# A change to a kernel

A Trainium2 kernel in raw Bass. Each change is traced through the code before it is run; then its result is given, and at the end why.

## The inputs

From the reference program:

~~~python
D_MODEL = 1024
BATCH = 1
SEQ = 512
DEPTH = 1
N_META = 16
BLOCK = 128
META_PAD = BLOCK - N_META
RET_HEADS = 4
RET_DK = D_MODEL // 8
RET_DV = D_MODEL // 4
DIFF_HEADS = 8
DIFF_HD = D_MODEL // 16
DIFF_VD = 2 * DIFF_HD
CONV_WIDTH = D_MODEL
CONV_K = 3
N_BRANCH = 3
BRANCH_W = D_MODEL
D_FF = 4 * D_MODEL
EPS = 1e-6
NEG_INF = -1e30
IN_WIDTHS = (RET_HEADS * RET_DK, RET_HEADS * RET_DK, RET_HEADS * RET_DV, RET_HEADS * RET_DV,
             2 * DIFF_HEADS * DIFF_HD, 2 * DIFF_HEADS * DIFF_HD, DIFF_HEADS * DIFF_VD,
             CONV_WIDTH, CONV_WIDTH, CONV_WIDTH, N_BRANCH * D_MODEL)
D_IN = sum(IN_WIDTHS)
GRID_W = 64
CTX_LEN = 256
N_HEADS_NA = 8
HEAD_DIM_NA = 64
WIN_H = 8
WIN_W = 16
NA_QCOLS = 16
NA_KCOLS = 32
N_HEADS_MLA = 8
MLA_Q_RANK = 768
MLA_KV_RANK = 256
MLA_NOPE_DIM = 64
MLA_ROPE_DIM = 32
MLA_V_DIM = 64
D_FF_2 = 2816
ROPE_BASE = 10000.0
RMS_EPS = 1e-6
ATTN_QBLOCK = 128
N_MOD = 9
HALF_STEP = 0.5
NA_WIDTH = N_HEADS_NA * HEAD_DIM_NA
def setup_inputs(seed=0):
    out = dict(first_inputs(seed))
    for name, value in second_inputs(seed + 1).items():
        if name != "x":
            out[name + "_2"] = value
    return out
def setup_inputs(seed=0):
    import zlib
    import numpy as np
    out = dict(_drawn_inputs(seed))
    spreads = {}
    factors = {'diff_subln_w': 7.076,
     'norm2_w': 3.551,
     'final_norm_w': 2.859,
     'norm_g_2': 5.271,
     'b_gate_2': 5.153,
     'g_q_lora_2': 8.0,
     'g_kv_lora_2': 8.0,
     'rpb_2': 8.0}
    for name, (base, spread) in spreads.items():
        noise = np.random.default_rng([zlib.crc32(name.encode()), seed]).standard_normal(out[name].shape)
        drawn = base * np.exp(spread * noise) if base else spread * noise
        out[name] = jnp.asarray(drawn.astype(out[name].dtype))
    for name, factor in factors.items():
        out[name] = (out[name] * factor).astype(out[name].dtype)
    return out
~~~

## The kernel

This version passes the check below. Parts that the changes do not touch are left out, as marked.

~~~python
import math
from contextlib import ExitStack
import numpy as np
import concourse.bass as bass
from concourse import mybir
F32 = mybir.dt.float32
F32R = mybir.dt.float32r
ALU = mybir.AluOpType
ACT = mybir.ActivationFunctionType
AX = mybir.AxisListType.X
P = 128
D = 1024
KC = D // P
SEQ = 512
META = 16
T1 = META + SEQ
CTX = 256
T2 = CTX + SEQ
NT = SEQ // P
EPS = 1e-6
NEG = -1e30
TILES = [(0, META)] + [(META + P * t, P) for t in range(NT)]
RET_H, RET_DK, RET_DV = 4, P, 2 * P
# ... lines 24 to 42 left out
    at = 0
# ... lines 44 to 86 left out
class Count:
    def __init__(self, base, *terms):
        self.base, self.terms = base, terms
    def __add__(self, n):
        return Count(self.base + n, *self.terms)
    @property
    def slot(self):
        return self.base % 2
    def value(self, add=0):
        v = self.base + add
        for reg, step in self.terms:
            v = reg * step + v
        return v
    def turns(self):
        return Count(self.base // 2, *((reg, step // 2) for reg, step in self.terms))
# ... lines 102 to 106 left out
def flat(ap, n):
    names = " ".join(f"d{i}" for i in range(len(ap.shape)))
    return ap.rearrange(f"{names} -> ({names})").rearrange("(r n) -> r n", n=n)
def val(count):
    return count.value() if isinstance(count, Count) else count
# ... lines 112 to 139 left out
G1 = [(0, T1 // 2), (T1 // 2, T1 // 2)]
# ... lines 141 to 143 left out
GM = [(META, SEQ)]
def build(nc, I, out):
    with ExitStack() as ctx:
        def sem(name):
            return ctx.enter_context(nc.semaphore(name))
# ... lines 149 to 151 left out
        def at(name, off, shape, dt=F32):
            return nc.alloc_sbuf_tensor_at(name, [P] + list(shape), dt, offset=base0 + off)
        top = [0]
        def seq(name, shape, dt=F32):
            n = 4 * int(np.prod(shape))
            t = at(name, top[0], shape, dt)
            top[0] += (n + 31) // 32 * 32
            return t
        raw = [seq(f"raw{s}", [KC, P]) for s in range(2)]
        wh = [seq(f"w_hi{s}", [KC, P], F32R) for s in range(2)]
        wl = [seq(f"w_lo{s}", [KC, P], F32R) for s in range(2)]
        const = seq("const", [CONST_N])
        col_a = seq("col_a", [65])
        col_b = seq("col_b", [72])
        col_c = seq("col_c", [72])
        silu_c = seq("silu_c", [KC, 2])
        ada = seq("ada", [72, 2])
# ... lines 169 to 174 stand in the diff
            a, n = _C[name]
            return const[lo:hi, a:a + n]
        ident = cst("ident")
        ones = cst("ones")
        eps_col = cst("eps")
        minus_half = cst("minus_half")
        ACT_B = KC * T1 * 4
        X = at("x1", PH, [KC, T1])
        HH = at("h_hi", PH + ACT_B, [KC, T1], F32R)
        HL = at("h_lo", PH + 2 * ACT_B, [KC, T1], F32R)
        BH = at("branch_hi", PH + 3 * ACT_B, [KC, SEQ], F32R)
        BL = at("branch_lo", PH + 4 * ACT_B, [KC, SEQ], F32R)
        MG = at("merged", PH + 5 * ACT_B, [KC, SEQ])
        SCR = PH + 6 * ACT_B
        tmp = [at(f"tmp{s}", SCR + s * 4 * T1, [T1]) for s in range(2)]
        sqb = [at(f"square{s}", SCR + (2 + s) * 4 * T1, [T1]) for s in range(2)]
        ssq = at("ssq", SCR + 4 * 4 * T1, [T1])
        rstd = at("rstd", SCR + 5 * 4 * T1, [T1])
# ... lines 193 to 199 left out
        ST_W = [T1 - max(q0, META) for q0, _ in TILES]
        ST_AT = [sum(ST_W[:c]) for c in range(5)]
        QT = list(enumerate(TILES))[1:]
# ... lines 203 to 231 left out
        cb = at("conv_b", S1, [SEQ])
        cc = at("conv_c", S1 + 4 * T1, [T1])
        cu = at("conv_u", S1 + 8 * T1, [T1])
        cy = at("conv_y", S1 + 12 * T1, [SEQ])
        sg = at("gate", S1 + 4 * 4 * T1, [SEQ])
# ... lines 237 to 242 stand in the diff
        lam_v = at("lam_v", PH + 3 * ACT_B + 4096 * 5 + 1536, [4, 64])
        lam_p = at("lam_p", PH + 3 * ACT_B + 4096 * 5 + 2560, [2, 64])
        AD = max(SCR_USED + 4 * T1, S1 + 6 * 4 * T1 + 2 * ACT_B)
        araw = [at(f"ada_raw{s}", AD + s * 4096, [2, ADA_W]) for s in range(2)]
# ... lines 247 to 250 left out
        H2H = at("h2_hi", PH + XM, [KC, SEQ], F32R)
        H2L = at("h2_lo", PH + 2 * XM, [KC, SEQ], F32R)
        Y2 = at("y2", PH, [KC, SEQ])
        U2 = PH + 3 * XM
        X2 = at("x2", U2 + 114432, [KC, SEQ])
        UL2 = at("u2_lo", PH + 3 * ACT_B, [KC, SEQ], F32R)
        UH2 = at("u2_hi", PH + 3 * ACT_B + XM, [KC, SEQ], F32R)
# ... lines 258 to 263 left out
        ctxr = [at(f"ctx_rows{t}", PH + 5 * ACT_B + 4096 * t, [D]) for t in range(2)]
        YC = at("ctx_y", PH + 5 * ACT_B, [KC, CTX])
        HCH = at("ctx_h_hi", PH + 5 * ACT_B + XC, [KC, CTX], F32R)
        HCL = at("ctx_h_lo", TOP, [KC, CTX], F32R)
        XCT = at("ctx_x", S1, [KC, CTX])
        UCH = at("ctx_u_hi", PH + 3 * ACT_B, [KC, CTX], F32R)
        UCL = at("ctx_u_lo", PH + 3 * ACT_B + XC, [KC, CTX], F32R)
# ... lines 271 to 326 left out
        NG = [at(f"na_merged{s}", PH + s * XC, [KC, CTX]) for s in range(2)]
        orow = [at(f"out_rows{s}", U2 + s * 4096, [D]) for s in range(2)]
        G = [ps(f"unit_acc{s}", 1024) for s in range(2)]
        A = [ps(f"aux{s}", 1024) for s in range(2)]
        raw_landed = [sem(f"raw_landed{s}") for s in range(4)]
        hi_split = sem("hi_split")
        lo_split = sem("lo_split")
        unit_done = sem("unit_done")
        evicted = [sem(f"evicted{s}") for s in range(2)]
# ... lines 336 to 343 stand in the diff
        lam_in = sem("lam_in")
        xT_done = sem("xT_done")
        xT_out = sem("xT_out")
        cols_done = sem("cols_done")
        cols_out = sem("cols_out")
        cols_act = sem("cols_act")
        lam_dve = sem("lam_dve")
        lam_act = sem("lam_act")
        nrm_sq = sem("nrm_sq")
        nrm_add = sem("nrm_add")
        nrm_sum = sem("nrm_sum")
        nrm_root = sem("nrm_root")
        ap_tmp = sem("ap_tmp")
        ap_hi = sem("ap_hi")
        ap_lo = sem("ap_lo")
# ... lines 359 to 392 left out
                return t[lo:rows, 0:n]
            return t[:, :].rearrange("p (s n) -> p s n", s=2)[lo:rows, :, 0:n]
        def like(ap, geo):
            return ap if len(geo) == 1 else two(ap, geo[0][1])
# ... lines 397 to 402 stand in the diff
        def ctx_slot(v):
            return (v.base - U_CX) % 4
        def ctx_kc(r):
            return 6 if r >= 60 else KC
        def ctx_landed(eng, v):
# ... lines 408 to 433 stand in the diff
                if u.terms:
                    alone(sp, sp_passed)
                sp.dma_start(raw[u.slot][:, 0:kc, 0:n], src.rearrange("(k p) n -> p k n", p=P)).then_inc(
                    raw_landed[u.slot], 16)
            def load_ada(q, group, piece):
                sp.wait_ge(ada_used, val(q + 1))
                if q.terms:
                    alone(sp, sp_passed)
                r = piece % 4 * 2 * P
                sp.dma_start(araw[q.slot][:, :, :],
                             I["w_ada_2"][0, r:r + 2 * P, bass.ds(val(group) * ADA_W, ADA_W)].rearrange(
                                 "(k p) n -> p k n", p=P)).then_inc(ada_landed[q.slot], 16)
            def cols(name, at_, n=P, j=None, r0=0, rn=D):
                w = I[name][0] if j is None else I[name][0, j]
                return w[r0:r0 + rn, bass.ds(at_, n)]
            def ret_cols(h, k):
                c, step = ((W_RQ, P), (W_RK, P), (W_RV, 256), (W_RV + P, 256), (W_RG, 256), (W_RG + P, 256))[k]
# ... lines 451 to 456 stand in the diff
            with sp.Fori(0, RET_H - 1) as h:
                for k in range(2, 6):
                    load(Count(U_RET + k, (h, 6)), ret_cols(h, k), KC, P)
                for k in range(2):
# ... lines 461 to 463 left out
            def load_branch(r):
                with sp.Fori(0, 2) as i:
# ... lines 466 to 471 left out
            with sp.Fori(0, DIFF_H // 2) as i:
                for e in range(2):
                    for k, c in enumerate((W_DQ, W_DK, W_DV)):
                        load(Count(U_DIFF + 3 * e + k, (i, 6)), cols("w_in", i * 256 + (c + e * P)), KC, P)
            load_branch(1)
            with sp.Fori(0, 2) as i:
                for e in range(4):
                    for k, c in enumerate((W_CB, W_CC, W_CX)):
# ... lines 480 to 484 left out
            for t in range(2):
                sp.dma_start(ctxr[t][:, :], I["ctx_2"][0, P * t:P * (t + 1), :]).then_inc(ctx_in, 16)
# ... lines 487 to 506 left out
            def ctx_load(u, src, kc):
                if u.terms or u.base - U_CX >= 4:
                    sp.wait_ge(lo_split, val(u + (-3)))
                elif u.base - U_CX < 2:
                    sp.wait_ge(lo_split, val(u + (-1)))
# ... lines 512 to 514 left out
                sp.dma_start(raw[s][:, 0:kc, :], src.rearrange("(k p) n -> p k n", p=P)).then_inc(raw_landed[s], 16)
# ... lines 516 to 552 left out
            def load_rpb():
                src = I["rpb_2"][0]
# ... lines 555 to 592 left out
            for t in range(NT):
                sp.wait_ge(o_cp, t + 1)
                sp.dma_start(grid[16 * t:16 * t + 16, :, :], orow[t % 2][:, :]).then_inc(o_st[t % 2], 16)
            for s in range(2):
                sp.wait_ge(o_st[s], 32)
        @block.tensor
        def _(pe):
            def tr(dst, src, k=P, k0=0):
                return pe.transpose(dst, src, ident[k0:k0 + k, k0:k0 + k])
            def unit(u, hi, lo, geo, kc=KC, n=P, ready=None, part=None, ws=None):
                w_hi, w_lo = (wh[u.slot], wl[u.slot]) if ws is None else (wh[ws], wl[ws])
                k0, k1 = part or (0, kc)
                if k0 == 0:
                    pe.wait_ge(lo_split, val(u + 1))
                    pe.wait_ge(evicted[u.slot], val(u.turns() + 1))
                s = u.slot
                for k in range(k0, k1):
                    if ready is not None:
                        pe.wait_ge(ready[0], ready[1] + k + 1)
                    for i, (w, x) in enumerate(((w_hi, hi), (w_hi, lo), (w_lo, hi))):
                        for j, (a, m) in enumerate(geo):
                            last = pe.matmul(G[s][0:n, 512 * j:512 * j + m], w[:, k, 0:n], x[:, k, a:a + m],
                                             start=(k == 0 and i == 0), stop=(k == kc - 1 and i == 2))
                if k1 == kc:
                    last.then_inc(unit_done, 1)
            norms = [0]
            def sum_squares(src, geo):
                norms[0] += 1
                pe.wait_ge(nrm_add, NSQ[norms[0]])
                for j, (a, m) in enumerate(geo):
# ... lines 623 to 642 stand in the diff
                for k in (1, 2):
                    unit(u + k, HH, HL, G1)
                for s in range(2):
                    pe.wait_ge(evicted[s], val(u.turns() + 2))
                for c, (q0, n) in enumerate(TILES):
                    if c >= 2:
                        pe.wait_ge(r_st, val(Count(c - 1, (h, 5))))
                    w = ST_W[c]
                    pe.matmul(A[c % 2][0:n, 0:w], rk[:, q0:q0 + n], rq[:, SEQ - w:SEQ],
                              start=True, stop=True).then_inc(r_sc, 1)
                unit(u + 3, HH, HL, G1)
# ... lines 654 to 656 left out
                for half in range(2):
                    for t, (q0, n) in reversed(list(enumerate(TILES))):
                        a = (t - 1) * RET_DV + half * P
                        dst = A[1][0:n, half * P:half * P + P] if t == 0 else A[0][:, a:a + P]
                        last = tr(dst, rvT[half][:, q0:q0 + n])
                last.then_inc(r_vt, 1)
                unit(u + 4, HH, HL, GM)
                pe.wait_ge(r_v, val(Count(1, (h, 1))))
                for t, (q0, n) in reversed(QT):
                    dst = A[0][:, (t - 1) * RET_DV:t * RET_DV]
                    for c in range(t, -1, -1):
                        k0, kn = TILES[c]
                        a = ST_AT[c] + q0 - max(k0, META)
                        last = pe.matmul(dst, rST[0:kn, a:a + n], rV[0:kn, c, :], start=(c == t), stop=(c == 0))
                last.then_inc(r_pv, 1)
                unit(u + 5, HH, HL, GM)
                pe.wait_ge(r_y, val(Count(1, (h, 1))))
                for half in range(2):
                    for t, (q0, n) in reversed(QT):
                        a = P * (t - 1)
                        last = tr(A[half][:, a:a + n], rY[:, t - 1, half * P:half * P + P])
# ... lines 678 to 700 left out
            def diff_head(i, e, more):
# ... lines 702 to 708 left out
                def qk(t):
                    q0, n = TILES[t]
# ... lines 711 to 724 left out
                def transpose_p(t):
                    q0, n = TILES[t]
# ... lines 727 to 733 left out
                    tr(meta_pT(t, n), p[0:n, 0:META], n).then_inc(d_tr, 1)
                def pv(t):
                    q0, n = TILES[t]
# ... lines 737 to 751 left out
                for t, (q0, n) in reversed(list(enumerate(TILES))):
                    dst = A[1][0:n, P:2 * P] if t == 0 else A[1][:, 512 + P * (t - 1):512 + P * t]
# ... lines 754 to 1098 left out
        def _(act):
            for s in range(2):
                act.sem_inc(evicted[s], 1)
            def split(v, kc=KC, back=1):
                act.drain()
                landed(act, v)
                if v.terms or v.base >= 2:
                    act.wait_ge(unit_done, val(v + (-back)))
                act.activation(wh[v.slot][:, 0:kc, :], raw[v.slot][:, 0:kc, :], ACT.Copy).then_inc(hi_split, 1)
# ... lines 1108 to 1110 left out
            nsq, nroot, nap = [0], [0], [0]
            def square(chunk, buf, n):
                if nsq[0] >= 2:
                    act.wait_ge(nrm_add, val(nsq[0] - 1))
                act.activation(buf[nsq[0] % 2][:, 0:n], chunk, ACT.Square).then_inc(nrm_sq, 1)
                nsq[0] += 1
            def square_in_turn(chunk, buf, n, i, e):
                act.wait_ge(nrm_add, val(turn(i, nsq[0] - 1 + e, 2)))
                alone(act, act_passed)
                act.activation(buf[(nsq[0] + e) % 2][:, 0:n].unsqueeze(1), chunk, ACT.Square).then_inc(nrm_sq, 1)
            def root(dst, geo, features):
                nroot[0] += 1
                act.drain()
                act.wait_ge(nrm_sum, nroot[0])
                n0 = geo[0][0]
                n1 = geo[-1][0] + geo[-1][1]
                v = dst[:, n0:n1]
                act.activation(like(v, geo), acc(A[0], geo), ACT.Ln, bias=eps_col, scale=1.0 / features)
                act.drain()
                act.activation(v, v, ACT.Exp, scale=-0.5).then_inc(nrm_root, 1)
            def hi_part(dst, src):
# ... lines 1132 to 1150 stand in the diff
                    done(u + k)
                    geo = G1 if k else GM
                    act.activation(like(dst[:, :], geo), acc(G[k % 2], geo), ACT.Copy).then_inc(evicted[k % 2], 1)
                    split(u + k + 2)
                act.wait_ge(r_vt, val(Count(1, (h, 1))))
                act.activation(rV[:, 1:5, :], A[0][:, :].rearrange("p (t n) -> p t n", t=4), ACT.Copy)
                act.activation(rV[0:META, 0, :], A[1][0:META, 0:RET_DV], ACT.Copy).then_inc(r_v, 1)
                for k in (4, 5):
                    done(u + k)
                    act.activation(rg[k - 4][:, :], acc(G[k % 2], GM), ACT.Silu).then_inc(evicted[k % 2], 1)
                    split(u + k + 2)
                for half in range(2):
                    act.wait_ge(r_tmp, val(Count(half + 1, (h, 2))))
                    act.activation(BH[:, bass.ds(h * 2 + half, 1), :], tmp[half][:, 0:SEQ].unsqueeze(1),
                                   ACT.Copy).then_inc(r_hi, 1)
            def merge(r):
                with act.Fori(0, KC) as n:
# ... lines 1168 to 1170 left out
                    act.activation(sg[:, :], acc(G[u.slot], GM), ACT.Sigmoid).then_inc(evicted[u.slot], 1)
                    split(u + 2)
                    split(u + 3)
                    if r == 2:
                        act.wait_ge(mg_add, val(Count(1, (n, 1))))
                        act.activation(MH[:, bass.ds(n, 1), :], MG[:, bass.ds(n, 1), :], ACT.Copy).then_inc(mg_hi, 1)
            merge(0)
            def diff_project(u, k, e):
                v = u + k
                done(v)
                geo = G1 if k else GM
                act.activation(like((dqs[e], dks[e], dvT)[k][:, :], geo), acc(G[v.slot], geo),
                               ACT.Copy).then_inc(evicted[v.slot], 1)
                split(v + 2)
            def diff_head(i, e, more):
# ... lines 1186 to 1191 left out
                def exps(t):
                    q0, n = TILES[t]
                    act.drain()
                    act.wait_ge(d_log, val(cnt(5 - t)))
                    for m in range(2):
                        p = dL[t % 2][m][0:n, 0:q0 + n]
                        last = act.activation(p, p, ACT.Exp, bias=dnb[0:n, t % 2, m:m + 1], scale=0.125,
                                              accum_out=dsum[0:n, t % 2, m:m + 1])
                    last.then_inc(d_exp, 1)
                def copy_pT(t):
                    q0, n = TILES[t]
# ... lines 1203 to 1205 left out
                    act.activation(dT[t % 2][:, 1:t + 1, :],
                                   A[1][:, 512:512 + P * t].rearrange("p (c n) -> p c n", n=P),
                                   ACT.Copy).then_inc(d_at, 1)
                def out_o(t):
                    q0, n = TILES[t]
# ... lines 1211 to 1213 left out
                    act.activation(dsq[:, :], A[1][:, 256:384], ACT.Square,
                                   accum_out=dss[:, t - 1:t]).then_inc(d_o, 1)
                head = i * 2 + e
                act.drain()
                act.activation(dR[:, :], rel[:, :], ACT.Copy,
                               scale=cst("slope8")[:, bass.ds(head, 1)]).then_inc(d_bias, 1)
# ... lines 1220 to 1223 left out
                act.activation(dV[:, 1:5, :], A[1][:, 512:1024].rearrange("p (c n) -> p c n", n=P),
                               ACT.Copy).then_inc(d_v, 1)
# ... lines 1226 to 1239 left out
                act.activation(BH[:, bass.ds(head, 1), :], A[0][:, 0:SEQ].unsqueeze(1), ACT.Copy,
                               scale=small[:, 0:1]).then_inc(d_hi, 1)
# ... lines 1242 to 1251 left out
            with act.Fori(0, KC // 2) as i:
                for e in range(2):
                    u = Count(U_CONV + 3 * e, (i, 6))
                    for k, dst in enumerate((cb, cc)):
# ... lines 1256 to 1258 left out
                        act.activation(like(dst[:, :], geo), acc(G[s], geo), ACT.Copy).then_inc(evicted[s], 1)
# ... lines 1260 to 1262 left out
                    act.activation(BH[:, bass.ds(i * 2 + e, 1), :], cy[:, :].unsqueeze(1), ACT.Copy).then_inc(c_hi, 1)
# ... lines 1264 to 1272 left out
            def ff_up(part):
                with act.Fori(0, 4) as i:
                    for e in range(2):
                        u = count(U_FF + e, (part, 16), (i, 2))
                        done(u)
                        act.activation(sqb[0][:, 0:SEQ], acc(G[u.slot], GM), ACT.Relu).then_inc(ff_r, 1)
                        split(u + 2)
                        act.wait_ge(evicted[u.slot], val(u.turns() + 2))
                        act.activation(BH[:, bass.ds(i * 2 + e, 1), :], sqb[1][:, 0:SEQ].unsqueeze(1),
                                       ACT.Copy).then_inc(ff_hi, 1)
# ... lines 1283 to 1287 left out
            for n in range(KC):
                u = Count(U_FF + 16 * (FF1 // D - 1) + n)
                done(u)
                act.activation(sqb[0][:, 0:SEQ], acc(G[u.slot], GM), ACT.Relu).then_inc(ff_r, 1)
                split(u + 2)
                act.wait_ge(evicted[u.slot], val(u.turns() + 2))
                act.activation(BH[:, n, :], sqb[1][:, 0:SEQ], ACT.Copy).then_inc(ff_hi, 1)
# ... lines 1295 to 1301 left out
            def modulate_chunk(i, shift, e, c, t, hi):
                act.wait_ge(ap_tmp, nap[0] + 1)
# ... lines 1304 to 1314 left out
            def ctx_split(v):
# ... lines 1316 to 1320 left out
                act.activation(wh[s][:, 0:kc, :], raw[s][:, 0:kc, :], ACT.Copy).then_inc(hi_split, 1)
# ... lines 1322 to 1326 left out
            def ctx_up(u, n):
                done(u)
                act.activation(tmc[0][:, :], acc(G[u.slot], GC), ACT.Silu).then_inc(evicted[u.slot], 1)
# ... lines 1330 to 1332 left out
                act.activation(UCH[:, n, :], tmc[1][:, :], ACT.Copy).then_inc(ff_hi, 1)
# ... lines 1334 to 1357 left out
            def squares2(src, ready):
                act.drain()
                act.wait_ge(ap_lo, nap[0])
# ... lines 1361 to 1363 left out
            def swiglu(base, f0, final, chores=None):
                def up(u, n):
                    done(u)
                    act.activation(tm2[0][:, 0:SEQ], acc(G[u.slot], GS), ACT.Silu).then_inc(
# ... lines 1368 to 1371 left out
                    act.activation(UH2[:, bass.ds(n, 1), :], tm2[1][:, 0:SEQ].unsqueeze(1),
                                   ACT.Copy).then_inc(ff_hi, 1)
                act.wait_ge(ap_lo, nap[0])
# ... lines 1375 to 1409 left out
            def na_ctx(k):
# ... lines 1411 to 1413 left out
                dst = kct[:, k, :] if k < 4 else vct[:, k - 4, :] if k < 8 else ckvc[:, k - 8, :] if k < 10 \
                    else mkr[0:QK, 0:CTX]
                act.activation(dst, acc(G[v.slot], GC, rows), ACT.Copy).then_inc(evicted[v.slot], 1)
# ... lines 1417 to 1432 left out
            def na_project(u, k, p):
                v = u + k
                dst = (nqs[p], nks[p], nvT)[k]
                done(v)
                act.activation(dst[:, 0:SEQ], acc(G[v.slot], GS), ACT.Copy).then_inc(evicted[v.slot], 1)
                split(v + 2)
            def low_rank_project(k):
                v = Count(U_LORA + k)
                done(v)
                if k < 2:
                    act.activation(ckvT[:, k, CTX:T2], acc(G[v.slot], GS), ACT.Copy).then_inc(evicted[v.slot], 1)
                    act.activation(ckvT[:, k, 0:CTX], ckvc[:, k, :], ACT.Copy)
                else:
                    act.activation(mkr[0:QK, CTX:T2], acc(G[v.slot], GS, QK), ACT.Copy).then_inc(evicted[v.slot], 1)
                    act.drain().then_inc(k_kr, 1)
                split(v + 2)
            def na_pair(i, p, last_pair):
# ... lines 1450 to 1454 left out
                for s in range(8):
# ... lines 1456 to 1458 left out
                    act.activation(nP[b][:, 0:256], nP[b][:, 0:256], ACT.Exp, bias=nst[:, b, 3:4], scale=0.125,
                                   accum_out=nst[:, b, 4:5])
                    act.activation(nP[b][:, 256:512], A[0][:, 512 * b + 256:512 * b + 512], ACT.Exp,
                                   bias=nst[:, b, 3:4], scale=0.125, accum_out=nst[:, b, 5:6]).then_inc(n_exp, 1)
# ... lines 1463 to 1470 left out
            for c in range(4):
                act.wait_ge(n_ot, c + 1)
                act.activation(NA_OH[:, c, :], A[c % 2][:, 0:SEQ], ACT.Copy).then_inc(n_hi, 1)
# ... lines 1474 to 1481 left out
            for k in range(6):
                u = Count(U_LORA + 3 + k)
                done(u)
                act.activation(cqT[:, k, :], acc(G[u.slot], GS), ACT.Copy).then_inc(evicted[u.slot], 1)
                split(u + 2)
                if k == 0:
                    act.wait_ge(ap_lo, nap[0])
# ... lines 1489 to 1492 left out
            def mla_q(u, e, kc):
                done(u)
                act.activation(mqs[e][0:QK, :], acc(G[u.slot], GS, QK), ACT.Copy).then_inc(evicted[u.slot], 1)
                split(u + 2, kc)
            def mla_kv(u, e, kc):
# ... lines 1498 to 1500 left out
                act.activation(two(mvT[:, :], T2 // 2)[NOPE:P], acc(G[s], G2, P, NOPE), ACT.Copy).then_inc(evicted[s], 1)
                split(u + 2, kc)
            def mla_head(i, e, more):
# ... lines 1504 to 1506 left out
                def exps(t):
# ... lines 1508 to 1510 left out
                    act.activation(mP[b][:, :], A[0][:, 0:T2], ACT.Exp, bias=mst[:, b, 1:2], scale=QK ** -0.5,
                                   accum_out=mst[:, b, 2:3]).then_inc(k_exp, 1)
                exps(0)
                for t in range(NT):
# ... lines 1515 to 1517 left out
                    act.activation(mT[t % 2][:, 0:4, :], A[1][:, 0:512].rearrange("p (c n) -> p c n", n=P),
                                   ACT.Copy).then_inc(k_at, 1)
# ... lines 1520 to 1527 left out
                act.activation(sgn[:, :], acc(G[una.slot], GS), ACT.Sigmoid,
                               bias=col_b[:, bass.ds(i * 2 + (48 + e), 1)]).then_inc(evicted[una.slot], 1)
# ... lines 1530 to 1538 left out
            for c in range(4):
                act.wait_ge(k_ot, c + 1)
                act.activation(ML_OH[:, c, :], A[c % 2][:, 0:SEQ], ACT.Copy).then_inc(k_hi, 1)
            def mla_merge(u, n, kc):
                split(u + 2)
                done(u)
                act.activation(sgl[:, :], acc(G[u.slot], GS), ACT.Sigmoid,
                               bias=col_b[:, bass.ds(n + (48 + KC), 1)]).then_inc(evicted[u.slot], 1)
                split(u + 3, kc)
                act.wait_ge(mg_add, val(turn(n, KC + 1, 1)))
                act.activation(MH2[:, bass.ds(n, 1), :], tm2[0][:, 0:SEQ].unsqueeze(1), ACT.Copy).then_inc(mg_hi, 1)
# ... lines 1550 to 1552 left out
            with act.Fori(0, 4) as i:
                for e in range(2):
                    u = Count(U_OUT2 + e, (i, 2))
                    done(u)
                    act.activation(Y2[:, bass.ds(i * 2 + e, 1), :], acc(G[u.slot], GS).unsqueeze(1),
                                   ACT.Copy).then_inc(evicted[u.slot], 1)
# ... lines 1559 to 1562 left out
            root(rs2, GS, D)
            squares2(X2, lambda c: act.wait_ge(x2_out, 2 * KC + c + 1))
            root(rs2, GS, D)
# ... lines 1566 to 1568 left out
            root(rs2, GS, D)
        @block.gpsimd
        def _(pool):
            pool.wait_ge(const_in, 16)
# ... lines 1573 to 1577 left out
                pool.tensor_tensor(dpow[:, :], dss2[:, :], minus_half[:, 0:NT], ALU.pow).then_inc(d_pow, 1)
            pool.wait_ge(ctx_out, KC)
            pool.memset(YC[:, :, :], 0.0).then_inc(y_zero, 1)
            pool.wait_ge(x2_out, KC)
            pool.memset(Y2[:, :, :], 0.0).then_inc(y_zero, 1)
            pool.memset(rpbT[:, :, :], 0.0).then_inc(rpb_zero, 1)
            for c in range(KC):
                pool.drain()
                pool.wait_ge(nrm_sq, 8 * KC + c + 1)
                if c == 0:
                    pool.tensor_copy(ss2[:, 0:SEQ], tm2[0][:, 0:SEQ]).then_inc(nrm_add, 1)
                else:
                    pool.tensor_tensor(ss2[:, 0:SEQ], ss2[:, 0:SEQ], tm2[c % 2][:, 0:SEQ], ALU.add).then_inc(nrm_add, 1)
            pool.wait_ge(n_tab, 1)
            for e in range(2):
                pool.tensor_copy(nBs[e][:, :, :], nB[:, :, e, :]).then_inc(n_bias, 1)
            with pool.Fori(0, NA_H // 2 - 1) as p:
# ... lines 1595 to 1601 left out
        def _(dve):
            def split(v, kc=KC):
                dve.wait_ge(hi_split, val(v + 1))
                s = v.slot
                dve.tensor_tensor(wl[s][:, 0:kc, :], raw[s][:, 0:kc, :], wh[s][:, 0:kc, :].bitcast(F32),
                                  ALU.subtract).then_inc(lo_split, 1)
# ... lines 1608 to 1610 left out
            nsq, nroot, nap = [0], [0], [0]
            def add_square(dst, buf, n, first):
                b = buf[nsq[0] % 2][:, 0:n]
                nsq[0] += 1
                dve.drain()
                dve.wait_ge(nrm_sq, nsq[0])
                if first:
                    dve.tensor_copy(dst, b).then_inc(nrm_add, 1)
                else:
                    dve.tensor_tensor(dst, dst, b, ALU.add).then_inc(nrm_add, 1)
            def add_in_turn(dst, buf, n, i, e):
                dve.drain()
                dve.wait_ge(nrm_sq, val(turn(i, nsq[0] + 1 + e, 2)))
                dve.tensor_tensor(dst, dst, buf[(nsq[0] + e) % 2][:, 0:n], ALU.add).then_inc(nrm_add, 1)
            def rooted():
                nroot[0] += 1
                dve.drain()
                dve.wait_ge(nrm_root, nroot[0])
            def scaled(chunks, bufs, hi, lo, scale):
                n0 = nap[0]
                def low(c):
                    dve.wait_ge(ap_hi, n0 + c + 1)
                    dve.tensor_tensor(lo(c), bufs(c), hi(c).bitcast(F32), ALU.subtract).then_inc(ap_lo, 1)
                for c in range(chunks):
                    if c >= 2:
                        dve.drain()
                    scale(c, bufs(c)).then_inc(ap_tmp, 1)
                    if c >= 1:
                        low(c - 1)
                low(chunks - 1)
                nap[0] += chunks
                dve.drain()
# ... lines 1643 to 1652 stand in the diff
            dve.tensor_reduce(small[:, 2:4], lam_p[:, :, :], AX, ALU.add).then_inc(lam_dve, 1)
            dve.tensor_scalar(small[:, 0:1], col_a[:, 48:49], 1.0 - LAM_INIT, None, ALU.mult)
# ... lines 1655 to 1673 stand in the diff
                split(u + 2)
                split(u + 3)
                for c, (q0, n) in enumerate(TILES):
                    dve.wait_ge(r_sc, val(Count(c + 1, (h, 5))))
                    w = ST_W[c]
                    d0 = max(q0, META) - q0
# ... lines 1680 to 1697 left out
                for t, _ in QT:
                    last = dve.tensor_scalar(rY[:, t - 1, :], head_psum(t), bag[:, t - 1, 0:1], rpow[:, t - 1:t],
                                             ALU.subtract, ALU.mult)
# ... lines 1701 to 1708 left out
                for half in range(2):
                    dve.wait_ge(r_hi, val(Count(half + 1, (h, 2))))
                    dve.tensor_tensor(BL[:, bass.ds(h * 2 + half, 1), :], tmp[half][:, 0:SEQ].unsqueeze(1),
                                      BH[:, bass.ds(h * 2 + half, 1), :].bitcast(F32), ALU.subtract).then_inc(br_lo, 1)
# ... lines 1713 to 1744 left out
            def merge_chunk(r, n, h, e, u):
# ... lines 1746 to 1753 left out
                else:
                    dve.tensor_tensor(tmp[0][:, 0:SEQ], acc(G[s], GS), sg[:, :], ALU.mult).then_inc(evicted[s], 1)
# ... lines 1756 to 1760 left out
                if r == 2:
                    dve.drain()
                    dve.wait_ge(mg_hi, n + 1)
                    dve.tensor_tensor(ML[:, n:n + 1, :], mg, MH[:, n:n + 1, :].bitcast(F32),
                                      ALU.subtract).then_inc(m_lo, 1)
# ... lines 1766 to 1768 left out
            def diff_head(i, e, more):
# ... lines 1770 to 1772 left out
                def logits(t):
                    q0, n = TILES[t]
# ... lines 1775 to 1795 left out
                def combine(t):
                    q0, n = TILES[t]
# ... lines 1798 to 1807 left out
                    dve.scalar_tensor_tensor(out=p0, in0=p0, scalar=drc[0:n, b, 0:1], in1=p1, op0=ALU.mult,
                                             op1=ALU.subtract).then_inc(d_att, 1)
# ... lines 1810 to 1825 left out
                dve.scalar_tensor_tensor(out=BL[:, c, :], in0=A[0][:, 0:SEQ].unsqueeze(1), scalar=small[:, 0:1],
                                         in1=BH[:, c, :].bitcast(F32), op0=ALU.mult,
                                         op1=ALU.subtract).then_inc(br_lo, 1)
# ... lines 1829 to 1839 left out
            for h in range(2):
                for e in range(4):
# ... lines 1842 to 1865 left out
                    dve.tensor_tensor(BL[:, c, :], cy[:, :].unsqueeze(1), BH[:, c, :].bitcast(F32),
                                      ALU.subtract).then_inc(br_lo, 1)
# ... lines 1868 to 1870 left out
            for n in range(KC):
# ... lines 1872 to 1874 left out
                dve.tensor_tensor(x, acc(G[u.slot], GS), x, ALU.add).then_inc(evicted[u.slot], 1)
# ... lines 1876 to 1883 left out
            def ff_up(part, final):
                for n in range(KC):
# ... lines 1886 to 1894 left out
                    dve.tensor_tensor(BL[:, n, :], sqb[1][:, 0:SEQ], BH[:, n, :].bitcast(F32),
                                      ALU.subtract).then_inc(ff_lo, 1)
# ... lines 1897 to 1921 left out
            def scale_part(c, t, x, r):
                dve.drain()
                dve.tensor_tensor(t, x[:, c, :], r, ALU.mult).then_inc(ap_tmp, 1)
            def low_part(c, t, hi, lo):
                nap[0] += 1
                dve.wait_ge(ap_hi, nap[0])
                dve.tensor_tensor(lo[:, c, :], t, hi[:, c, :].bitcast(F32), ALU.subtract).then_inc(ap_lo, 1)
            def ff_down(part, final):
                for n in range(KC):
# ... lines 1931 to 1933 left out
                    dve.tensor_tensor(x, acc(G[u.slot], GS), x, ALU.add).then_inc(evicted[u.slot], 1)
# ... lines 1935 to 1956 left out
            def ctx_split(v):
                r, s, kc = v.base - U_CX, ctx_slot(v), ctx_kc(v.base - U_CX)
                dve.wait_ge(hi_split, val(v + 1))
                dve.tensor_tensor(wl[s][:, 0:kc, :], raw[s][:, 0:kc, :], wh[s][:, 0:kc, :].bitcast(F32),
                                  ALU.subtract).then_inc(lo_split, 1)
# ... lines 1962 to 1966 left out
            def ctx_up(u, n, f):
# ... lines 1968 to 1971 left out
                dve.tensor_tensor(tmc[1][:, :], acc(G[s], GC), tmc[0][:, :], ALU.mult).then_inc(evicted[s], 1)
# ... lines 1973 to 1975 left out
                dve.tensor_tensor(UCL[:, n, :], tmc[1][:, :], UCH[:, n, :].bitcast(F32), ALU.subtract).then_inc(ff_lo, 1)
            def ctx_down(u, n, final):
                for e in range(2):
# ... lines 1979 to 1981 left out
                    dve.tensor_tensor(y, acc(G[v.slot], GC), y, ALU.add).then_inc(evicted[v.slot], 1)
# ... lines 1983 to 2026 left out
            def swiglu(base, f0, final, chores=None):
                def up(u, n, fcount):
# ... lines 2029 to 2032 left out
                    dve.tensor_tensor(tm2[1][:, 0:SEQ], acc(G[s], GS), tm2[0][:, 0:SEQ], ALU.mult).then_inc(evicted[s], 1)
# ... lines 2034 to 2037 left out
                    dve.tensor_tensor(UL2[:, c, :], tm2[1][:, 0:SEQ].unsqueeze(1), UH2[:, c, :].bitcast(F32),
                                      ALU.subtract).then_inc(ff_lo, 1)
                def down(u, n, last):
                    done(u)
                    y = Y2[:, bass.ds(n, 1), :]
                    dve.tensor_tensor(y, acc(G[u.slot], GS).unsqueeze(1), y, ALU.add).then_inc(evicted[u.slot], 1)
# ... lines 2044 to 2182 left out
            for c in range(4):
                dve.wait_ge(n_hi, c + 1)
                dve.tensor_tensor(NA_OL[:, c, :], A[c % 2][:, 0:SEQ], NA_OH[:, c, :].bitcast(F32),
                                  ALU.subtract).then_inc(n_lo, 1)
# ... lines 2187 to 2273 left out
            for c in range(4):
                dve.wait_ge(k_hi, c + 1)
                dve.tensor_tensor(ML_OL[:, c, :], A[c % 2][:, 0:SEQ], ML_OH[:, c, :].bitcast(F32),
                                  ALU.subtract).then_inc(k_lo, 1)
            def mla_merge(u, n, kc):
# ... lines 2279 to 2282 left out
                dve.tensor_tensor(tm2[1][:, 0:SEQ], acc(G[s], GS), sgl[:, :], ALU.mult).then_inc(evicted[s], 1)
# ... lines 2284 to 2292 left out
                dve.tensor_tensor(ML2[:, c, :], tm2[0][:, 0:SEQ].unsqueeze(1), MH2[:, c, :].bitcast(F32),
                                  ALU.subtract).then_inc(m_lo, 1)
# ... lines 2295 to 2337 left out
~~~

## The check

Each version is built for the chip and then run in the instruction-level simulator with its race detector on. The run must end, and the outputs must be finite and agree with the reference within bounds. A version can fail by a data race, a semaphore race, a deadlock, NaN or inf, wrong values, a read of memory that it has not written, or a refusal by the build. The simulator fills memory that was never written with NaN and refuses most reads of bytes that still belong to an earlier tile.

## Change 1, to the kernel above

~~~diff
--- before.py
+++ after.py
@@ -169,6 +169,8 @@
         gain = [seq(f"gain{i}", [KC, 2]) for i in range(3)]
         resg = [seq(f"res_gain{i}", [KC, 2]) for i in range(3)]
         small = seq("small", [8])
+        row_sum = seq("row_sum", [8])
+        row_rstd = seq("row_rstd", [8])
         rope = seq("rope", [2, SEQ])
         PH = top[0]
         def cst(name, lo=0, hi=P):
@@ -237,6 +239,8 @@
         MH = at("merged_hi", S1 + 6 * 4 * T1, [KC, SEQ], F32R)
         ML = at("merged_lo", S1 + 6 * 4 * T1 + ACT_B, [KC, SEQ], F32R)
         xt = [at(f"x_rows{t}", PH + 3 * ACT_B + 4096 * t, [D]) for t in range(5)]
+        row_sq_to = at("row_squares", PH + 5 * ACT_B, [D])
+        X_ORDER = (1, 0) + tuple(range(2, KC))
         rows_a = at("rows_a", PH + 3 * ACT_B + 4096 * 5, [P])
         rows_b = at("rows_b", PH + 3 * ACT_B + 4096 * 5 + 512, [P])
         rows_c = at("rows_c", PH + 3 * ACT_B + 4096 * 5 + 1024, [P])
@@ -336,8 +340,15 @@
         const_in = sem("const_in")
         pe_passed, act_passed = sem("pe_passed"), sem("act_passed")
         sp_passed, dve_passed = sem("sp_passed"), sem("dve_passed")
-        x_in = sem("x_in")
+        x_in = [sem(f"x_in{t}") for t in range(5)]
         rows_in = sem("rows_in")
+        rows_more_in = sem("rows_more_in")
+        row_sq = sem("row_sq")
+        row_std = sem("row_std")
+        row_rec = sem("row_rec")
+        row_up = sem("row_up")
+        cols_more = sem("cols_more")
+        x_kept = sem("x_kept")
         decay_in = sem("decay_in")
         rel_in = sem("rel_in")
         rope_in = sem("rope_in")
@@ -397,6 +408,7 @@
         def meta_pT(t, n):
             a = P if t == 4 else 512 + P * t
             return A[1][0:META, a:a + n]
+        XT0 = P - META
         def landed(eng, v):
             loads = v.base // 2 - (CX // 4 if v.base >= U_FA else 0)
             eng.wait_ge(raw_landed[v.slot], val(Count(16 * loads + 16, *((r, 8 * st) for r, st in v.terms))))
@@ -408,26 +420,20 @@
             s, turns = ctx_slot(v), (v.base - U_CX) // 4
             eng.wait_ge(raw_landed[s], 16 * (turns + 1 + (U_CX // 2 if s < 2 else 0)))
         NSQ = {}
-        for k, chunks in enumerate((8, 8, 8, 8, 8, 8, 8, 8, 8, 2, 6, 8, 8, 8)):
+        for k, chunks in enumerate((8, 8, 8, 8, 8, 8, 8, 8, 2, 6, 8, 8, 8)):
             NSQ[k + 1] = NSQ.get(k, 0) + chunks
         block = ctx.enter_context(nc.Block())
         @block.sync
         def _(sp):
             sp.dma_start(const[:, :], I["const"]).then_inc(const_in, 16)
-            for t, (q0, n) in enumerate(TILES):
-                src = I["meta_tokens"] if t == 0 else I["x"][0, P * (t - 1):P * t, :]
-                sp.dma_start(xt[t][0:n, :], src).then_inc(x_in, 16)
             row = 0
             for src, n in ((I["norm1_w"], 8), (I["norm2_w"], 8), (I["final_norm_w"], 8), (I["conv_w"], 24),
                            (I["diff_subln_w"], 1), (I["c_2"], 8), (I["c_ctx_2"], 8)):
                 sp.dma_start(rows_a[row:row + n, :], flat(src, P)).then_inc(rows_in, 16)
                 row += n
-            row = 0
-            for src, n in ((I["norm_g_2"], 48), (I["b_gate_2"], 16), (I["g_q_lora_2"], 6), (I["g_kv_lora_2"], 2)):
-                sp.dma_start(rows_b[row:row + n, :], flat(src, P)).then_inc(rows_in, 16)
-                row += n
-            sp.dma_start(rows_c[0:72, :], flat(I["b_ada_2"], P)).then_inc(rows_in, 16)
-            sp.dma_start(lam_v[:, :, :], I["diff_lambda"].partition_broadcast(P)).then_inc(lam_in, 16)
+            for t, (q0, n) in enumerate(TILES):
+                src = I["meta_tokens"] if t == 0 else I["x"][0, P * (t - 1):P * t, :]
+                sp.dma_start(xt[t][0:n, :], src).then_inc(x_in[t], 16)
             def load(u, src, kc, n):
                 if u.terms or u.base >= 2:
                     sp.wait_ge(lo_split, val(u + (-1)))
@@ -451,6 +457,12 @@
                 return cols("w_in", h * step + c)
             for k in range(2):
                 load(Count(k), ret_cols(0, k), KC, P)
+            row = 0
+            for src, n in ((I["norm_g_2"], 48), (I["b_gate_2"], 16), (I["g_q_lora_2"], 6), (I["g_kv_lora_2"], 2)):
+                sp.dma_start(rows_b[row:row + n, :], flat(src, P)).then_inc(rows_more_in, 16)
+                row += n
+            sp.dma_start(rows_c[0:72, :], flat(I["b_ada_2"], P)).then_inc(rows_more_in, 16)
+            sp.dma_start(lam_v[:, :, :], I["diff_lambda"].partition_broadcast(P)).then_inc(lam_in, 16)
             sp.dma_start(DT[:, :, :], I["decay"]).then_inc(decay_in, 16)
             sp.dma_start(rel[:, :], I["rel"]).then_inc(rel_in, 16)
             sp.dma_start(rope[NOPE:QK, :, :], I["rope"]).then_inc(rope_in, 16)
@@ -623,20 +635,29 @@
                     last = pe.matmul(A[0][:, 512 * j:512 * j + m], ones, src[:, a:a + m], start=True, stop=True)
                 last.then_inc(nrm_sum, 1)
             pe.wait_ge(const_in, 16)
-            pe.wait_ge(rows_in, 16 * 12)
-            tr(A[0][:, 0:65], rows_a[0:65, :], 65)
+            pe.wait_ge(rows_in, 16 * 7)
+            tr(A[0][:, 0:65], rows_a[0:65, :], 65).then_inc(cols_done, 1)
+            def x_chunk(c):
+                if c >= 2:
+                    pe.wait_ge(x_kept, X_ORDER.index(c - 2) + 1)
+                for t, (q0, n) in enumerate(TILES):
+                    if c == 1:
+                        pe.wait_ge(x_in[t], 16)
+                    last = tr(A[c % 2][:, XT0 + q0:XT0 + q0 + n], xt[t][0:n, P * c:P * (c + 1)], n)
+                last.then_inc(xT_done, 1)
+            x_chunk(1)
+            pe.wait_ge(cols_out, 1)
+            x_chunk(0)
+            pe.wait_ge(row_rec, 1)
+            for t, (q0, n) in enumerate(TILES):
+                last = tr(G[1][:, XT0 + q0:XT0 + q0 + n], row_rstd[0:n, t:t + 1].to_broadcast([n, P]), n)
+            last.then_inc(row_up, 1)
+            for c in range(2, KC):
+                x_chunk(c)
+            pe.wait_ge(rows_more_in, 16 * 5)
+            pe.wait_ge(x_kept, KC)
             tr(A[0][:, 128:200], rows_b[0:72, :], 72)
-            tr(A[0][:, 256:328], rows_c[0:72, :], 72).then_inc(cols_done, 1)
-            pe.wait_ge(x_in, 16 * 5)
-            pe.wait_ge(cols_out, 1)
-            for c in range(KC):
-                if c >= 2:
-                    pe.wait_ge(xT_out, val(c - 1))
-                for t, (q0, n) in enumerate(TILES):
-                    dst = A[c % 2][:, 512:512 + n] if t == 0 else A[c % 2][:, P * (t - 1):P * t]
-                    last = tr(dst, xt[t][0:n, P * c:P * (c + 1)], n)
-                last.then_inc(xT_done, 1)
-            sum_squares(ssq, G1)
+            tr(A[0][:, 256:328], rows_c[0:72, :], 72).then_inc(cols_more, 1)
             def retention(h):
                 u = Count(U_RET, (h, 6))
                 unit(u, HH, HL, GM, ready=(ap_lo, 0))
@@ -1132,19 +1153,28 @@
                 nap[0] += 1
                 act.wait_ge(ap_tmp, nap[0])
                 act.activation(dst, src, ACT.Copy).then_inc(ap_hi, 1)
+            act.wait_ge(const_in, 16)
+            act.wait_ge(row_sq, 1)
+            for t, (q0, n) in enumerate(TILES):
+                act.drain()
+                act.wait_ge(x_in[t], 16)
+                act.activation(row_sq_to[0:n, :], xt[t][0:n, :], ACT.Square, accum_out=row_sum[0:n, t:t + 1])
+            act.drain()
+            act.activation(row_sum[:, 0:5], row_sum[:, 0:5], ACT.Sqrt, bias=eps_col, scale=1.0 / D).then_inc(row_std, 1)
+            split(Count(0))
+            for k, c in enumerate(X_ORDER):
+                act.wait_ge(xT_done, k + 1)
+                act.activation(X[:, c, :], A[c % 2][:, XT0:XT0 + T1], ACT.Copy).then_inc(x_kept, 1)
+                if k:
+                    hi_part(HH[:, X_ORDER[k - 1], :], tmp[X_ORDER[k - 1] % 2][:, :])
+                if k == 3:
+                    split(Count(1))
+            hi_part(HH[:, KC - 1, :], tmp[(KC - 1) % 2][:, :])
             act.wait_ge(cols_out, 1)
             c2 = col_a[:, 49:65].rearrange("p (e k) -> p k e", e=2)
             act.activation(silu_c[:, :, :], c2, ACT.Silu).then_inc(cols_act, 1)
             act.wait_ge(lam_dve, 1)
             act.activation(small[:, 4:6], small[:, 2:4], ACT.Exp).then_inc(lam_act, 1)
-            for v in range(2):
-                split(Count(v))
-            for c in range(KC):
-                act.wait_ge(xT_out, c + 1)
-                square(X[:, c, :], sqb, T1)
-            root(rstd, G1, D)
-            for c in range(KC):
-                hi_part(HH[:, c, :], tmp[c % 2][:, :])
             with act.Fori(0, RET_H) as h:
                 u = Count(U_RET, (h, 6))
                 for k, dst in enumerate((rq, rk, rvT[0], rvT[1])):
@@ -1643,10 +1673,30 @@
             dve.memset(ada[:, :, 1], 0.0)
             dve.sem_inc(ada_used, 2)
             dve.sem_inc(ada_out, 1)
+            dve.memset(row_sum[:, :], 1.0).then_inc(row_sq, 1)
             dve.wait_ge(cols_done, 1)
-            dve.tensor_copy(col_a[:, :], A[0][:, 0:65])
+            dve.tensor_copy(col_a[:, :], A[0][:, 0:65]).then_inc(cols_out, 1)
+            dve.wait_ge(row_std, 1)
+            dve.reciprocal(row_rstd[:, 0:5], row_sum[:, 0:5]).then_inc(row_rec, 1)
+            split(Count(0))
+            dve.wait_ge(row_up, 1)
+            def x_low(c):
+                nap[0] += 1
+                dve.wait_ge(ap_hi, nap[0])
+                dve.tensor_tensor(HL[:, c, :], tmp[c % 2][:, :], HH[:, c, :].bitcast(F32), ALU.subtract).then_inc(ap_lo, 1)
+            for k, c in enumerate(X_ORDER):
+                dve.wait_ge(x_kept, k + 1)
+                dve.drain()
+                dve.scalar_tensor_tensor(out=tmp[c % 2][:, :], in0=X[:, c, :], scalar=col_a[:, c:c + 1],
+                                         in1=G[1][:, XT0:XT0 + T1], op0=ALU.mult, op1=ALU.mult).then_inc(ap_tmp, 1)
+                if k:
+                    x_low(X_ORDER[k - 1])
+                if k == 4:
+                    split(Count(1))
+            x_low(KC - 1)
+            dve.wait_ge(cols_more, 1)
             dve.tensor_copy(col_b[:, :], A[0][:, 128:200])
-            dve.tensor_copy(col_c[:, :], A[0][:, 256:328]).then_inc(cols_out, 1)
+            dve.tensor_copy(col_c[:, :], A[0][:, 256:328])
             dve.wait_ge(lam_in, 16)
             dve.tensor_tensor(lam_p[:, :, :], lam_v[:, 0:4:2, :], lam_v[:, 1:4:2, :], ALU.mult)
             dve.drain()
@@ -1655,19 +1705,7 @@
             dve.wait_ge(lam_act, 1)
             dve.scalar_tensor_tensor(out=small[:, 1:2], in0=small[:, 4:5], scalar=LAM_INIT, in1=small[:, 5:6],
                                      op0=ALU.add, op1=ALU.subtract)
-            for v in range(2):
-                split(Count(v))
-            for c in range(KC):
-                dve.wait_ge(xT_done, c + 1)
-                dve.tensor_copy(X[:, c, META:T1], A[c % 2][:, 0:SEQ])
-                dve.tensor_copy(X[:, c, 0:META], A[c % 2][:, SEQ:T1]).then_inc(xT_out, 1)
-                if c >= 1:
-                    add_square(ssq[:, :], sqb, T1, c == 1)
-            add_square(ssq[:, :], sqb, T1, False)
-            rooted()
-            scaled(KC, lambda c: tmp[c % 2][:, :], lambda c: HH[:, c, :], lambda c: HL[:, c, :],
-                   lambda c, b: dve.scalar_tensor_tensor(out=b, in0=X[:, c, :], scalar=col_a[:, c:c + 1],
-                                                         in1=rstd[:, :], op0=ALU.mult, op1=ALU.mult))
+            dve.drain()
             dve.wait_ge(decay_in, 16)
             with dve.Fori(0, RET_H) as h:
                 u = Count(U_RET, (h, 6))
~~~

### Trace

1. Hunks in order.
   - SBUF: adds `row_sum` and `row_rstd` (8 floats each), `row_sq_to` (4096 bytes at PH + 5*ACT_B), and `X_ORDER = (1, 0, 2, ..., 7)`.
   - Semaphores: `x_in` becomes five; `rows_more_in`, `row_sq`, `row_std`, `row_rec`, `row_up`, `cols_more` and `x_kept` are new.
   - `XT0 = 112`. The `NSQ` tuple loses one leading 8.
   - SP: `rows_a` comes first, then x rows, then loads 0 and 1, then `rows_b`, `rows_c` and lambda.
   - PE: x transposes go to `A[c % 2]` columns 112 to 640 in the new order. A broadcast transpose of `row_rstd` goes to `G[1]`. The first `sum_squares` is gone.
   - ACT: row squares, Sqrt, evacuation to X, `hi_part` interleaved, splits moved. Its first `square` and `root` are gone.
   - DVE: `reciprocal`, `scalar_tensor_tensor` and `x_low` interleaved. The first adds, `rooted` and `scaled` are gone.

2. Do the transposes stay inside banks? Tile 0 takes 112..128, tile 1 takes 128..256, and tile 4 (q0=400) takes 512..640. The 512 boundary falls on a tile start, so each output lies in one bank. The `col_a` columns 0..65 share bank 0 of `A[0]` with chunk 0, but `pe.wait_ge(cols_out, 1)` stands before `x_chunk(0)`.

3. Reuse of A: chunk 2 waits `x_kept` 2 (index of 0 is 1), chunk 3 waits 1, and chunk 4 waits 3. ACT evacuates in the order 1, 0, 2, 3, so `x_kept` 2 means chunk 0 is out of `A[0]`. `x_in[t]` is awaited for c == 1, which PE runs first. Both hold.

4. Row statistics: DVE sets `row_sum` to 1.0 and raises `row_sq`, which ACT awaits, so rows 16..127 of column 0 are finite. ACT drains before every Square and before the Sqrt. DVE waits `row_std`, and PE waits `row_rec`. The transpose of `[n, 128]` with step 0 gives `G[1][p, q] = rstd[q]`, and `row_up` guards its reader. `row_sq_to` lies clear of `xt` and the lambda tiles (those end 23552 bytes past PH + 3*ACT_B, it begins at 33792). The placements of `DT` and `rel` are left out.

5. `G[1]` later: `unit(u + 1)` overwrites it. Unit 0 first waits `ap_lo` 8, and `x_low(7)` follows the last read of `G[1]` through `ap_tmp` and `ap_hi`. That is ordered.

6. Unit 0 at k = 0 waits only `ap_lo` 1, which now marks chunk 1. Is chunk 0 complete? PE has already waited `x_kept` 8. ACT raises that after `hi_part` number 6, which needs `ap_tmp` 6, and DVE raised `ap_tmp` 6 after a drain that follows four `x_low` calls. Chunk 0's pair has been written by then.

7. `tmp` is indexed by `c % 2`, while the order is 1, 0, 2, 3. DVE by hand:
   - k=0, c=1: waits `x_kept` 1, writes `tmp[1]`, `ap_tmp` 1.
   - k=1, c=0: waits `x_kept` 2, writes `tmp[0]`, `ap_tmp` 2, then `x_low(1)` waits `ap_hi` 1 and reads `tmp[1]`.
   - k=2, c=2: waits `x_kept` 3, drains, writes `tmp[0]` again, `ap_tmp` 3, and only then runs `x_low(0)`, which reads `tmp[0]`.
   
   Consecutive chunks 0 and 2 share one buffer.

8. ACT against that:
   - k=1 copies chunk 0 (`x_kept` 2), then `hi_part` of chunk 1 reads `tmp[1]`.
   - k=2 copies chunk 2 with `.then_inc(x_kept, 1)` to 3, then `hi_part(HH[:, 0, :], tmp[0])` waits `ap_tmp` 2 and reads `tmp[0]`.
   
   Can DVE's k=2 write be held behind that read? Its waits so far are `x_kept` 3 and, from `x_low(1)`, `ap_hi` 1. The read raises `ap_hi` 2, and DVE awaits 2 only in `x_low(0)`, after its write. `dve.drain()` covers DVE's own work only. ACT's read follows the instruction that released DVE, so the read and the write are unordered and close together.

9. Values also suffer. Even if ACT reads first, `x_low(0)` computes scaled chunk 2 minus `HH[:, 0, :]`, so HL for chunk 0 is wrong. Later trips alternate properly: k=3 writes `tmp[1]`, whose readers of chunk 1 finished with `x_low(1)`; k=4 writes `tmp[0]` after `x_low(2)` in trip 3; k=7 writes `tmp[1]` after `x_low(5)` in trip 6.

10. Splits: ACT's `split(Count(1))` comes at k == 3, and DVE's at k == 4 waits `hi_split` 2. There is no cycle. `col_b` and `col_c` are copied before the drain ahead of `lam_dve`; ACT waits for `lam_dve` before its first evictions, and PE waits for those before it writes A again.

11. Removed norm and absolute counts: the Python counters shift together, but Pool keeps `pool.wait_ge(nrm_sq, 8 * KC + c + 1)`, first value 65. In the old tuple that was the ninth norm (squares 65..72), just ahead of the 2 and 6 chunk norms. It is now the eighth, with squares 57..64. Pool would wait for 65 while `nrm_add` stays at 56, and PE's `sum_squares` needs 64. This is a hang, but far later in the run, in the second block.

12. Weighing: two faults stand. The `tmp[0]` overwrite comes in the third trip of the very first norm, and its accesses have no ordering on any schedule. The same place also yields wrong values. The Pool count hangs much later. The race detector should report the `tmp[0]` conflict between ACT's read and DVE's write first.

Verdict before the run: it fails with a data race (chance of passing: 2 in 100).

### Result

The version failed with a data race.

~~~text
RaceCondition: Single-core race (core 0)
WRITE(tmp0_77) without proper synchronization with prior op READ(tmp0_77) which is Activation instruction #12, but this WRITE is only synchronized with Activation instructions through #11.
Prior Instruction I-11533 : ACT Activation wait:S[ap_tmp]>=2 out=[dt.float32r@h_hi_72_set:[[4224, 128], [1, 528]]] in=[dt.float32@tmp0_77_set:[[528, 128], [1, 528]], 0, 1, 0] func=ActivationFunctionType.Copy  update:S[ap_hi]++1
Current Instruction I-14957 : DVE TensorScalarPtr out=[dt.float32@tmp0_77_set:[[528, 128], [1, 528]]] in=[dt.float32@x1_71_set+1056:[[4224, 128], [1, 528]], dt.float32@col_a_56_set+2:[[65, 128], [1, 1]], dt.float32@unit_acc1_set+112:[[1024, 128], [1, 528]]] op0=AluOpType.mult reverse0=False op1=AluOpType.mult reverse1=False apply_transpose=False is_tensor_scalar_addr=False is_scalar_tensor_tensor=True is_tensor_tensor_scan=False negate_second_output=False  update:S[ap_tmp]++1
~~~

## Trying a fix

Steps 7 and 8 found this: `tmp0_77` is `tmp[0]`; ACT's `ap_tmp` 2 read is chunk 0's `hi_part`, instruction #12, and DVE's write is chunk 2, ordered only through #11. Buffers must alternate by position. Step 11's Pool count of 65 must become 57.

~~~diff
--- before.py
+++ after.py
@@ -1167,5 +1167,5 @@
                 act.activation(X[:, c, :], A[c % 2][:, XT0:XT0 + T1], ACT.Copy).then_inc(x_kept, 1)
                 if k:
-                    hi_part(HH[:, X_ORDER[k - 1], :], tmp[X_ORDER[k - 1] % 2][:, :])
+                    hi_part(HH[:, X_ORDER[k - 1], :], tmp[(k - 1) % 2][:, :])
                 if k == 3:
                     split(Count(1))
@@ -1614,5 +1614,5 @@
             for c in range(KC):
                 pool.drain()
-                pool.wait_ge(nrm_sq, 8 * KC + c + 1)
+                pool.wait_ge(nrm_sq, 7 * KC + c + 1)
                 if c == 0:
                     pool.tensor_copy(ss2[:, 0:SEQ], tm2[0][:, 0:SEQ]).then_inc(nrm_add, 1)
@@ -1684,9 +1684,10 @@
                 nap[0] += 1
                 dve.wait_ge(ap_hi, nap[0])
-                dve.tensor_tensor(HL[:, c, :], tmp[c % 2][:, :], HH[:, c, :].bitcast(F32), ALU.subtract).then_inc(ap_lo, 1)
+                dve.tensor_tensor(HL[:, c, :], tmp[X_ORDER.index(c) % 2][:, :], HH[:, c, :].bitcast(F32),
+                                  ALU.subtract).then_inc(ap_lo, 1)
             for k, c in enumerate(X_ORDER):
                 dve.wait_ge(x_kept, k + 1)
                 dve.drain()
-                dve.scalar_tensor_tensor(out=tmp[c % 2][:, :], in0=X[:, c, :], scalar=col_a[:, c:c + 1],
+                dve.scalar_tensor_tensor(out=tmp[k % 2][:, :], in0=X[:, c, :], scalar=col_a[:, c:c + 1],
                                          in1=G[1][:, XT0:XT0 + T1], op0=ALU.mult, op1=ALU.mult).then_inc(ap_tmp, 1)
                 if k:
~~~

Chunk 2's write to `tmp[0]` now follows `x_low(1)`, which waited for ACT's read of chunk 1; chunk 0 sits in `tmp[1]` until `x_low(0)` has read it. Every later trip alternates the same way, and no wait is added. Pool's norm now counts squares 57 to 64. The remaining risk is another absolute norm count, or an overlap of `row_squares`, in lines left out, which weighs moderately against a likely pass. Chance of passing: 77 in 100.

The patched version passed the check.

The pass bears out the alternating buffers and shows neither of the two risks that the forecast left to unprinted lines. The patch cures the race: it adds no wait, keeps `X_ORDER` and the interleaving, and gives up no part of the change. The Pool hunk was not run alone, so the hang that it removes rests on the count. The patched version was not run on a chip.

## Why change 1 failed

The rule, from the code and the first message: a write into one of two shared buffers must be ordered after the other engine's last read of it. `dve.drain()` orders DVE alone. The original `scaled` ran chunks 0 to 7, so `low(c - 2)` had waited for that read before chunk c overwrote its buffer.

The second rule is for Pool: an absolute count moves with every norm taken out before it.

A chip running the failing version would be harmed: `x_low(0)` follows the overwrite in DVE's own order, so the chunk 0 pair is wrong even if ACT reads in time (not run).

The trace in hindsight. The forecast of a data race was right. Steps 7 and 8 decided it, and they hold.

The second fault, in step 11, recounts correctly: the eighth norm covers squares 57 to 64, yet Pool waits for 65. The patched version has `7 * KC + c + 1`, first value 57; the hang itself was not run. Step 4 left the placements of `DT` and `rel` open, as their lines are not printed; the pass suggests no conflict in the simulator.

To carry over. When a change permutes the order of chunks that pick a buffer by `c % 2`, check that consecutive chunks still alternate, and that each overwrite is ordered after every read of the old chunk, by the other engine and by the writer's own. When a norm leaves the counted sequence, recount absolute waits such as Pool's on `nrm_sq`.
